# A change to a kernel

A Trainium2 kernel in raw Bass. Each change is traced through the code before it is run; then its result is given, and at the end why.

## The inputs

From the reference program:

~~~python
D_MODEL = 1024
BATCH = 1
SEQ = 512
DEPTH = 2
CHUNK = 64
D_MIX = D_MODEL
HEAD_DIM = 64
N_Q_HEADS = 8
N_KV_HEADS = 2
GQA_GROUP = N_Q_HEADS // N_KV_HEADS
D_ATTN = N_Q_HEADS * HEAD_DIM
D_KV = N_KV_HEADS * HEAD_DIM
WINDOW = 128
WINDOW_CHUNKS = WINDOW // CHUNK
ROPE_THETA = 10000.0
D_LRU = D_MIX - D_ATTN
LRU_BLOCKS = 8
LRU_BLOCK_DIM = D_LRU // LRU_BLOCKS
LRU_CONV_WIDTH = 4
LRU_C = 8.0
D_IN_PROJ = D_ATTN + 2 * D_KV + 2 * D_LRU
D_FF = 3 * D_MODEL
FFN_CONV_WIDTH = 3
N_MOD = 6
NORM_EPS = 1e-6
MASK_VALUE = -1e30
kernel_name = "hybrid_swa_sink_rglru_convffn_sandwich_adaln"
~~~

The reference program's inputs, by name, type and shape:

~~~text
x: float32 [1, 512, 1024]
c: float32 [1, 1024]
positions: int32 [1, 512]
ada_w: float32 [2, 1024, 6144]
ada_b: float32 [2, 6144]
mix_pre_g: float32 [2, 1024]
mix_post_g: float32 [2, 1024]
w_in: float32 [2, 1024, 1792]
attn_sinks: float32 [2, 8]
lru_conv_w: float32 [2, 4, 512]
lru_conv_b: float32 [2, 512]
lru_w_a: float32 [2, 8, 64, 64]
lru_b_a: float32 [2, 512]
lru_w_x: float32 [2, 8, 64, 64]
lru_b_x: float32 [2, 512]
lru_lambda: float32 [2, 512]
grp_g_attn: float32 [2, 512]
grp_g_lru: float32 [2, 512]
w_out: float32 [2, 1024, 1024]
ffn_pre_g: float32 [2, 1024]
ffn_post_g: float32 [2, 1024]
ffn_w_up: float32 [2, 1024, 6144]
ffn_conv_w: float32 [2, 3, 6144]
ffn_conv_b: float32 [2, 6144]
ffn_w_down: float32 [2, 3072, 1024]
~~~

## The kernel

This version passes the check below. Parts that the changes do not touch are left out, as marked.

~~~python
import numpy as np
import concourse.bass as bass
from concourse import mybir
from contextlib import ExitStack
P = 128
DEPTH, SEQ, D = 2, 512, 1024
CHUNK, HD, NQ, NKV = 64, 64, 8, 2
D_ATTN, D_LRU = 512, 512
DFF = 3072
EPS = 1e-6
MASK = -1e30
THETA = 10000.0
KT = D // P
AT, LT = D_ATTN // P, D_LRU // P
QT = SEQ // P
PAIRS = DFF // P
GROUPS = PAIRS // KT
PROJ = ["k"] + ["q"] * AT + ["v"] + ["x"] * LT + ["g"] * LT
NPROJ = len(PROJ)
NOUT = KT
GSTEP = 3 * KT
NCH = NPROJ + NOUT + GROUPS * GSTEP
NMOD = 6
CONVW = 4
# ... lines 25 to 52 left out
        self.sem, self.n, self.marks = sem, 0, 0
# ... lines 54 to 57 left out
GRP = 6
SLOTS_W = 6
PE_SHIFT = (1, 3, 5, 7)
SLAB = GRP * P
HALF = SEQ // 2
BACK = 2
def build(nc, A):
# ... lines 65 to 67 left out
    with ctx:
# ... lines 69 to 78 left out
        def sem(name):
            return ctx.enter_context(nc.semaphore(name))
# ... lines 81 to 84 left out
        I = sb("I", [P, 4, SEQ])
# ... lines 86 to 103 left out
        ones = sb("ones", [P, P])
        ident = sb("ident", [P, P])
        R = sb("R", [P, 4, SEQ])
# ... lines 107 to 122 left out
        ps = ctx.enter_context(nc.psum_tensor("ps", [P, 8 * SEQ], fp32))
        def bank(b, n=1):
            return ps[:, b * SEQ:(b + n) * SEQ]
        def xt(j):
            return x[:, j * SEQ:(j + 1) * SEQ]
        def yt(j):
            return y[:, j * SEQ:(j + 1) * SEQ]
# ... lines 130 to 150 left out
        RING = [n for n in range(DEPTH * NCH) if n not in SIDE]
        def ring_next(n, ahead):
            at_ = RING.index(n) + ahead
# ... lines 154 to 174 left out
        def block_pair(n, kt):
            if n < GRP:
                at_ = slice(kt * SLAB + n * P, kt * SLAB + (n + 1) * P)
# ... lines 178 to 205 left out
        last_sq = sqo[0:2]
# ... lines 207 to 211 left out
        chunk_done, half_done = sem("chunk_done"), sem("half_done")
# ... lines 213 to 225 left out
        ssq_ready, cols_ready, sd_ready = sem("ssq_ready"), sem("cols_ready"), sem("sd_ready")
        rs_ready, rb_ready = sem("rs_ready"), sem("rb_ready")
        post_summed, post_cols, post_sd = sem("post_summed"), sem("post_cols"), sem("post_sd")
        post_rs, post_rb = sem("post_rs"), sem("post_rb")
        fac_ready, last_ready, y_scaled = sem("fac_ready"), sem("last_ready"), sem("y_scaled")
        x_half, xsq_ready, x_summed = sem("x_half"), sem("xsq_ready"), sem("x_summed")
        x_cols, x_sd, x_rs, x_rb = sem("x_cols"), sem("x_sd"), sem("x_rs"), sem("x_rb")
        sq_ready, sq_used = sem("sq_ready"), sem("sq_used")
# ... lines 234 to 239 stand in the diff
        swap_ready, v_pad = sem("swap_ready"), sem("v_pad")
        gate_mm, gates_done, aT_ready, b2_ready = sem("gate_mm"), sem("gates_done"), sem("aT_ready"), sem("b2_ready")
        root_ready, gated_ready, drive_ready = sem("root_ready"), sem("gated_ready"), sem("drive_ready")
# ... lines 243 to 245 left out
        gelu_ready, l_ready, lsq_ready = sem("gelu_ready"), sem("l_ready"), sem("lsq_ready")
        out_copied = sem("out_copied")
        p_base, p_taps, p_gelu, p_mul = sem("p_base"), sem("p_taps"), sem("p_gelu"), sem("p_mul")
        pair_hi, dn_half = sem("pair_hi"), sem("dn_half")
# ... lines 250 to 257 left out
        def pair_done(l, stage, h, i):
            if h == 0:
                return half_done, halves_before(l, stage) + i + 1
            first = [0, NPROJ, FFN0, NCH - GRP][stage]
            return chunk_done, l * NCH + first + 2 * i + 2
        def pair_bank(h, i):
            return bank([[0, 1, 2, 6], [3, 4, 5, 7]][h][i])
        def part_of(h):
            return slice(h * HALF, (h + 1) * HALF)
        STAT_BANK = [0, 4]
        POST_BANK = [1, 7]
        X_BANK = [6, 7]
        def norm_half(l, k, h):
            return 2 * (2 * l + k) + h + 1
        def folded(l, k, h):
            return h == 0 or (k == 1 and l == DEPTH - 1)
# ... lines 274 to 283 left out
        def two_heads(two, w):
            first = two * 2 * SEQ + w * P
            return y[:, first:first + P]
        def turned(j, n, h):
            first = j // 2 * 2 * SEQ + h * SEQ + j % 2 * CHUNK
            step = 2 * SEQ - CHUNK if j % 2 else CHUNK
            if n == 1:
                rows = y[:, first:first + SEQ].rearrange("p (w m q) -> p w m q", w=4, m=2)
# ... lines 292 to 307 left out
        FIRST_X = PROJ.index("x")
# ... lines 309 to 341 left out
        def _(sp):
# ... lines 343 to 358 left out
            def refill(n):
# ... lines 360 to 364 left out
                else:
                    sp.wait_ge(chunk_done, ring_next(n, -SLOTS_W) + 1)
# ... lines 367 to 387 left out
            for l in range(DEPTH):
                for i in range(NCH):
# ... lines 390 to 393 left out
                    if i in (NPROJ - 1, NCH - KT - 1):
                        first = l * NCH + (NPROJ + NOUT if i == NPROJ - 1 else NCH) - 2
                        sp.wait_ge(chunk_done, l * NCH + i + 1)
# ... lines 397 to 400 left out
            for q in range(2):
                sp.wait_ge(x_half, halves + q + 1)
                sp.dma_start(out4[:, 4 * q:4 * q + 4, part_of(0)], x4[:, 4 * q:4 * q + 4, part_of(0)]).then_inc(stored, 16)
            for q in range(4):
                sp.wait_ge(x_half, halves + 2 + q + 1)
                sp.dma_start(out4[:, 2 * q:2 * q + 2, part_of(1)], x4[:, 2 * q:2 * q + 2, part_of(1)]).then_inc(stored, 16)
            sp.wait_ge(stored, 16 * 6)
        @block.gpsimd
        def _(pool):
# ... lines 410 to 425 left out
            def link(ins):
                W.mark(ins)
                pool.wait_ge(pool_self, W.n)
# ... lines 429 to 454 left out
            pool.wait_ge(o_mm, QT)
# ... lines 456 to 465 left out
        def _(act):
# ... lines 467 to 476 left out
            def sd_step(m, src, dim, groups=1):
                act.wait_ge(cols_ready, m + 1)
                nc.scalar.activation(sd8[:, 0:groups * QT], src[:, 0:groups * QT], ACT.Sqrt, bias=eps,
                                     scale=1.0 / dim).then_inc(sd_ready, 1)
            def square(l, k, s, src):
                if s >= 2 or l or k:
                    act.wait_ge(sq_used, add_no(l, k, s) - 2)
                nc.scalar.activation(sqb[add_no(l, k, s) % 2], src, ACT.Square).then_inc(sq_ready, 1)
            def post_root(l, k, h):
                at_ = slice(2 * h, 2 * h + 2)
                act.wait_ge(post_cols, norm_half(l, k, h))
                sums = bank(STAT_BANK[h])[:, 0:2]
                if k == 0:
                    nc.scalar.activation(sdp[:, at_], sums, ACT.Sqrt, scale=1.0 / D).then_inc(post_sd, 1)
# ... lines 491 to 496 left out
            def x_root(l, k, h):
                act.wait_ge(x_cols, norm_half(l, k, h))
                nc.scalar.activation(sdx[:, 2 * h:2 * h + 2], bank(STAT_BANK[h])[:, 2:4], ACT.Sqrt, bias=eps,
                                     scale=1.0 / D).then_inc(x_sd, 1)
            def hi_half(l, k, h, j):
                bias = mod[:, l * NMOD + 3, :] if k == 0 else mod[:, (l + 1) * NMOD, :]
                act.wait_ge(tmp_ready, h_ready(l, k, h, j))
                if j >= 4 and h == 0:
                    act.wait_ge(chunk_done, l * NCH + (NPROJ + NOUT if k == 0 else NCH))
                nc.scalar.activation(hH[:, j, part_of(h)], yt(j)[:, part_of(h)], ACT.Identity,
                                     bias=bias[:, j:j + 1], scale=1.0).then_inc(hi_ready, 1)
# ... lines 508 to 524 left out
            def rope_tables():
# ... lines 526 to 531 left out
                nc.scalar.activation(cosT[:, :], cosT[:, :], ACT.Identity, bias=ones[:, 0:1],
                                     scale=-2.0).then_inc(rope_ready, 1)
            for kt in range(KT):
# ... lines 535 to 540 left out
                nc.scalar.activation(hH[:, kt, :], rt(kt), ACT.Identity, bias=mod[:, 0, kt:kt + 1],
                                     scale=1.0).then_inc(hi_ready, 1)
            split_step(GRP)
            def in_swaps(l, h, i):
                if i < 2:
                    cols = slice(0, 2 * HALF)
                else:
                    cols = slice(0, HALF)
                act.wait_ge(*pair_done(l, IN_, h, i))
                if rope_no(l, h, i) > 2:
                    act.wait_ge(rope_done, rope_no(l, h, i) - 2)
                if i == 2:
                    if h == 0:
                        act.wait_ge(v_pad, l + 1)
                    nc.scalar.activation(vT[:, CHUNK + h * HALF:CHUNK + (h + 1) * HALF],
                                         pair_bank(h, i)[:, HALF:2 * HALF], ACT.Copy).then_inc(v_copied, 1)
                for q4 in range(4):
                    o = q4 ^ 1
                    last = nc.scalar.activation(swaps[rope_no(l, h, i) % 2][32 * q4:32 * q4 + 32, cols],
                                                pair_bank(h, i)[32 * o:32 * o + 32, cols], ACT.Copy)
                last.then_inc(swap_ready, 1)
            for l in range(DEPTH):
                B = l * NCH
                par_l = par[:, l, :]
                def x_bias(j):
                    act.wait_ge(chunk_done, B + FIRST_X + j + 1)
                    nc.scalar.activation(xc[:, j, :], bank(in_bank(FIRST_X + j)), ACT.Identity, bias=pcol(l, "lcb", j),
                                         scale=pcol(l, "lcw", (CONVW - 1) * LT + j)).then_inc(x_base, 1)
# ... lines 569 to 596 left out
                def decays(j):
# ... lines 598 to 601 left out
                    nc.scalar.activation(R[:, j, :], R[:, j, :], ACT.Tanh, bias=half_log,
                                         scale=half_log).then_inc(aT_ready, 1)
# ... lines 604 to 857 left out
                for g in range(GROUPS):
                    for c in range(GRP if g == 0 else 0, 2 * KT):
# ... lines 860 to 867 left out
                        act.wait_ge(chunk_done, n + 1)
                        col = g * KT + p + (c % 2) * PAIRS
                        nc.scalar.activation(
                            R[:, c % 4, :], bank(up_bank(u)), ACT.Identity,
                            bias=par_l[:, COLS["fcb"] + col:COLS["fcb"] + col + 1],
                            scale=pcol(l, "fcw", 2 * 2 * PAIRS + col)).then_inc(f_base, 1)
                        if c % 2:
                            act.wait_ge(f_mul, f_no(l, u) // 2)
                            nc.scalar.activation(mH[:, p, :], I[:, 2 + p % 2, :], ACT.Copy).then_inc(act_hi, 1)
# ... lines 877 to 882 left out
                D0 = B + down_no(GROUPS - 1, 0)
                N0 = B + NCH
                def scale(j, part):
                    if l == DEPTH - 1:
                        nc.scalar.activation(scaled[j // 4][:, j % 4, part], yt(j)[:, part], ACT.Copy,
                                             scale=fac[:, l, 3, j:j + 1]).then_inc(y_scaled, 1)
# ... lines 889 to 893 left out
                split_step(D0 + 6)
                split_step(D0 + 7)
                if l == DEPTH - 1:
                    act.wait_ge(fac_ready, 2 * l + 2)
                scale(0, slice(0, SEQ))
                scale(1, slice(0, SEQ))
                def down_squares(h, i):
                    act.wait_ge(dn_half, l * 6 + 3 * h + i + 1)
                    src = y4[:, 2 + 2 * i:4 + 2 * i, part_of(h)]
                    two = lambda t: t.rearrange("p (j t) -> p j t", j=2)
                    if i == 0:
                        nc.scalar.activation(two(sum_of[h]), src, ACT.Square)
                    elif i == 1:
                        s = 1 + h
                        act.wait_ge(sq_used, add_no(l, 1, s) - 2)
                        nc.scalar.activation(two(sqb[add_no(l, 1, s) % 2]), src, ACT.Square).then_inc(sq_ready, 1)
                    else:
                        nc.scalar.activation(two(last_sq[h]), src, ACT.Square).then_inc(last_ready, 1)
                    scale(2 + 2 * i, part_of(h))
                    scale(3 + 2 * i, part_of(h))
                split_step(N0)
                down_squares(0, 0)
                split_step(N0 + 1)
                down_squares(0, 1)
# ... lines 918 to 925 stand in the diff
                split_step(N0 + 2)
                x_squares(l, 1, 0, 0)
                split_step(N0 + 3)
# ... lines 929 to 931 left out
                hi_half(l, 1, 0, 0)
                hi_half(l, 1, 0, 1)
                down_squares(1, 2)
                hi_half(l, 1, 0, 2)
                hi_half(l, 1, 0, 3)
                hi_half(l, 1, 0, 4)
                post_root(l, 1, 1)
                hi_half(l, 1, 0, 5)
                split_step(N0 + 4)
                hi_half(l, 1, 0, 6)
                hi_half(l, 1, 0, 7)
# ... lines 943 to 957 stand in the diff
            V = Tally(dve_self)
            TT, TS, STT = nc.vector.tensor_tensor, nc.vector.tensor_scalar, nc.vector.scalar_tensor_tensor
            def self_wait():
                dve.wait_ge(dve_self, V.n)
            def link(ins):
                V.mark(ins)
                self_wait()
            def lo_chunk(n):
                if n is None or n >= DEPTH * NCH:
                    return
                dve.wait_ge(w_hi, w_no(n))
                TT(low_of(n), raw_of(n), high_of(n).bitcast(fp32), ALU.subtract).then_inc(w_lo, 1)
# ... lines 970 to 990 left out
            def factors(l, which):
# ... lines 992 to 996 left out
                elif which == 1:
                    TT(fac[:, l, which, :], m, g, ALU.mult).then_inc(fac_ready, 1)
# ... lines 999 to 1001 left out
            def add_square(l, k, s, h):
                dve.wait_ge(sq_ready, add_no(l, k, s))
                TT(sum_of[h], sum_of[h], sqb[add_no(l, k, s) % 2], ALU.add).then_inc(sq_used, 1)
                dve.wait_ge(sq_used, add_no(l, k, s))
            def all_added(l, k, h):
                if folded(l, k, h):
                    first = sum_of[h][:, 0:HALF]
# ... lines 1009 to 1012 left out
            def post_recip(l, k, h):
                dve.wait_ge(post_sd, norm_half(l, k, h))
                at_ = slice(2 * h, 2 * h + 2)
                nc.vector.reciprocal(rsp[:, at_], sdp[:, at_]).then_inc(post_rs, 1)
            def x_update(l, k, h, q):
                dve.wait_ge(post_rb, norm_half(l, k, h))
                if k == 0:
                    dve.wait_ge(out_copied, l * KT + 4 * h + 4)
                xs, ys = x4[:, 4 * q:4 * q + 4, part_of(h)], y4[:, 4 * q:4 * q + 4, part_of(h)]
                rb = bank(POST_BANK[h])[:, 0:HALF]
                final = k == 1 and l == DEPTH - 1
                if final:
                    ys = scaled[q][:, :, part_of(h)]
# ... lines 1026 to 1033 left out
                if final and h:
                    for j in range(2):
                        two = slice(2 * j, 2 * j + 2)
                        TT(xs[:, two, :], xs[:, two, :], ys[:, two, :], ALU.add).then_inc(x_half, 1)
                else:
                    TT(xs, xs, ys, ALU.add).then_inc(x_half, 1)
            def x_fold(l, k, h, q):
                dve.wait_ge(xsq_ready, 2 * (norm_half(l, k, h) - 1) + q + 1)
                TT(xsq[q][:, 0:2 * HALF], xsq[q][:, 0:2 * HALF], xsq[q][:, 2 * HALF:], ALU.add).then_inc(x_summed, 1)
            def x_recip(l, k, h):
                dve.wait_ge(x_sd, norm_half(l, k, h))
                at_ = slice(2 * h, 2 * h + 2)
                nc.vector.reciprocal(rsx[:, at_], sdx[:, at_]).then_inc(x_rs, 1)
            def tmp_half(l, k, h, j):
                gains = fac[:, l, 2, :] if k == 0 else fac[:, l + 1, 0, :]
                dve.wait_ge(x_rb, norm_half(l, k, h))
                dve.wait_ge(x_half, 2 * (norm_half(l, k, h) - 1) + j // 4 + 1)
                STT(out=yt(j)[:, part_of(h)], in0=xt(j)[:, part_of(h)], scalar=gains[:, j:j + 1],
                    in1=bank(X_BANK[h])[:, 0:HALF], op0=ALU.mult, op1=ALU.mult).then_inc(tmp_ready, 1)
            def lo_half(l, k, h, j):
                bias = mod[:, l * NMOD + 3, :] if k == 0 else mod[:, (l + 1) * NMOD, :]
                dve.wait_ge(hi_ready, h_ready(l, k, h, j))
                STT(out=hL[:, j, part_of(h)], in0=yt(j)[:, part_of(h)], scalar=bias[:, j:j + 1],
                    in1=hi_of(hL)[:, j, part_of(h)], op0=ALU.add, op1=ALU.subtract).then_inc(lo_ready, 1)
# ... lines 1058 to 1063 left out
            TT(csil, craw, ctmp, ALU.mult).then_inc(csil_ready, 1)
# ... lines 1065 to 1073 left out
            for h in range(1, 4):
                dve.wait_ge(presq_ready, h + 1)
                TT(scr[:, :], scr[:, :], presq[h], ALU.add).then_inc(presq_used, 1)
                dve.wait_ge(presq_used, h)
            TT(ssq, scr[:, 0:SEQ], scr[:, SEQ:2 * SEQ], ALU.add).then_inc(ssq_ready, 1)
# ... lines 1079 to 1082 left out
            for kt in range(KT):
# ... lines 1084 to 1088 left out
                if kt == 0:
                    dve.wait_ge(sd_ready, 1)
                    nc.vector.reciprocal(rs8[:, 0:QT], sd8[:, 0:QT]).then_inc(rs_ready, 1)
# ... lines 1092 to 1107 left out
                TT(mod[:, 0, kt:kt + 1], sums, bias_col(0, kt, 1), ALU.add).then_inc(shift_ready, 1)
                dve.wait_ge(slab_hi, kt + 1)
                TT(slab_of(wL, kt), slab_of(raw, kt), slab_of(wH, kt).bitcast(fp32), ALU.subtract).then_inc(slab_lo, 1)
# ... lines 1111 to 1119 left out
            def rope(l, h, i):
                wide = 2 if i < 2 else 1
                cols = slice(0, wide * HALF)
                r = rope_no(l, h, i)
                t1 = [scr[:, SEQ:SEQ + wide * HALF], R[:, 3, 0:wide * HALF]][r % 2]
                t2 = swaps[r % 2][:, cols]
                turn = lambda table: table[:, part_of(h)].unsqueeze(1).broadcast_to([P, wide, HALF])
                both = lambda t: t.rearrange("p (j t) -> p j t", j=wide)
                dve.wait_ge(swap_ready, r)
                V.mark(TT(both(t1), both(pair_bank(h, i)[:, cols]), turn(cosT), ALU.mult))
                link(TT(both(t2), both(t2), turn(sinT), ALU.mult))
                if i == 0:
                    TT(kd[:, CHUNK + h * HALF:CHUNK + (h + 1) * HALF], t1[:, 0:HALF], t2[:, 0:HALF], ALU.add)
                    windows = lambda t: t[:, HALF:].rearrange("p (w q) -> p w q", w=4)
                    TT(turned(0, 1, h), windows(t1), windows(t2), ALU.add).then_inc(rope_done, 1)
                elif i == 1:
                    windows = lambda t: t.rearrange("p (j w q) -> p j w q", j=2, w=4)
                    TT(turned(1, 2, h), windows(t1), windows(t2), ALU.add).then_inc(rope_done, 1)
                else:
                    windows = lambda t: t.rearrange("p (w q) -> p w q", w=4)
                    TT(turned(3, 1, h), windows(t1), windows(t2), ALU.add).then_inc(rope_done, 1)
            for l in range(DEPTH):
                B = l * NCH
# ... lines 1143 to 1151 left out
                def softmax(t):
                    m8, e8 = mx[t % 2], es[t % 2]
                    sink = par_l[:, COLS["sink"]:COLS["sink"] + NQ]
                    dve.wait_ge(s_mm, l * QT + t + 1)
# ... lines 1156 to 1162 left out
                    TT(e8, sink, m8, ALU.add).then_inc(s_sub, 1)
                def normalise(t):
                    sc = scores[t % 2].rearrange("p (s k) -> p s k", s=NQ)
                    e8, d8 = es[t % 2], den[t % 2]
                    dve.wait_ge(s_exp, l * QT + t + 1)
                    link(TT(d8, d8, e8, ALU.add))
                    link(nc.vector.reciprocal(d8, d8))
                    TT(sc, sc, d8.unsqueeze(2).broadcast_to([P, NQ, P]), ALU.mult).then_inc(p_ready, 1)
                def taps(j):
                    acc = bank(in_bank(FIRST_X + j))
                    dve.wait_ge(x_base, l * LT + j + 1)
                    for k in range(CONVW - 2, -1, -1):
                        back = CONVW - 1 - k
                        ins = STT(out=xc[:, j, back:], in0=acc[:, 0:SEQ - back],
# ... lines 1177 to 1180 left out
                    ins.then_inc(taps_done, 1)
# ... lines 1182 to 1188 left out
                def gated(j):
                    dve.wait_ge(gates_done, l * LT + j + 1)
                    STT(out=I[:, j, :], in0=I[:, j, :], scalar=1.0, in1=xc[:, j, :],
                        op0=ALU.add, op1=ALU.mult).then_inc(gated_ready, 1)
                def drive(j):
                    dve.wait_ge(root_ready, l + 1)
                    dve.wait_ge(gated_ready, l * LT + j + 1)
                    TT(I[:, j, :], I[:, j, :], R[:, j, :], ALU.mult).then_inc(drive_ready, 1)
                def scan(j):
                    dve.wait_ge(drive_ready, l * LT + j + 1)
                    nc.vector.tensor_tensor_scan(yt(AT + j), Adec[:, j, :], I[:, j, :], 0.0,
                                                 ALU.mult, ALU.add).then_inc(scan_done, 1)
                def product(j):
# ... lines 1202 to 1206 left out
                    TT(yt(AT + j), yt(AT + j), xc[:, j, :], ALU.mult).then_inc(l_ready, 1)
                def attn_low(t):
                    dve.wait_ge(attn_hi, l * QT + t + 1)
                    at_ = slice(t * P, (t + 1) * P)
                    for j in range(AT):
# ... lines 1212 to 1217 stand in the diff
                    TT(ratio, sd8[:, 0:QT], rs8[:, QT:2 * QT], ALU.mult).then_inc(rs_ready, 1)
                    V.mark(STT(out=eps_a, in0=sd8[:, 0:QT], scalar=EPS * D, in1=sd8[:, 0:QT], op0=ALU.mult, op1=ALU.mult))
                def lru_scaled(j):
                    dve.wait_ge(rb_ready, l + 2)
                    STT(out=yt(AT + j), in0=yt(AT + j), scalar=pcol(l, "g_lru", j), in1=bank(7),
                        op0=ALU.mult, op1=ALU.mult).then_inc(lru_tmp, 1)
                def lru_low(j):
                    dve.wait_ge(lru_hi, lru_no(l, j))
                    TT(mL[:, AT + j, :], yt(AT + j), mH[:, AT + j, :].bitcast(fp32), ALU.subtract).then_inc(lru_lo, 1)
                O0 = B + NPROJ
                if l == 0:
# ... lines 1229 to 1236 left out
                    rope(l, 0, 0)
                    rope(l, 0, 1)
                    mod_unit(19)
                    rope(l, 0, 2)
# ... lines 1241 to 1291 left out
                    drive(3)
                    scan(2)
                    product(1)
                    product(2)
# ... lines 1296 to 1302 stand in the diff
                    lru_scaled(1)
                    lru_scaled(2)
                    lru_scaled(3)
                    lru_low(0)
# ... lines 1307 to 1310 left out
                else:
                    rope(l, 1, 0)
# ... lines 1313 to 1316 left out
                    rope(l, 1, 1)
                    rope(l, 1, 2)
# ... lines 1319 to 1357 left out
                    scan(2)
                    lo_chunk(O0 + 4)
                    product(2)
# ... lines 1361 to 1367 stand in the diff
                    lru_scaled(2)
                    lru_low(0)
                    lru_low(1)
# ... lines 1371 to 1376 left out
                def pair_taps(h, p):
                    dve.wait_ge(p_base, l * 6 + 3 * h + p + 1)
                    at_ = h * HALF
                    for back in (1, BACK):
                        for c in (2 * p, 2 * p + 1):
                            col = p + (c % 2) * PAIRS
                            w = pcol(l, "fcw", (2 - back) * 2 * PAIRS + col)
                            buf, acc = R[:, c % 4, :], pair_bank(h, p)[:, (c % 2) * HALF:(c % 2 + 1) * HALF]
                            if h:
                                V.mark(STT(out=buf[:, at_:at_ + back], in0=edge[:, c, BACK - back:BACK], scalar=w,
                                           in1=buf[:, at_:at_ + back], op0=ALU.mult, op1=ALU.add))
                            ins = STT(out=buf[:, at_ + back:at_ + HALF], in0=acc[:, 0:HALF - back], scalar=w,
                                      in1=buf[:, at_ + back:at_ + HALF], op0=ALU.mult, op1=ALU.add)
# ... lines 1390 to 1396 left out
                    ins.then_inc(p_taps, 1)
# ... lines 1398 to 1402 left out
                def pair_low(h, p):
# ... lines 1404 to 1407 left out
                    ins = TT(mL[:, p, part_of(h)], I[:, 2 + p % 2, part_of(h)], mH[:, p, part_of(h)].bitcast(fp32),
                             ALU.subtract)
                    if h:
                        ins.then_inc(act_lo, 1)
# ... lines 1412 to 1490 left out
                for g in range(GROUPS):
                    for c in range(GRP if g == 0 else 0, 2 * KT):
# ... lines 1493 to 1497 left out
                        buf, acc = R[:, c % 4, :], bank(up_bank(u))
# ... lines 1499 to 1504 left out
                        if c % 2:
                            dve.wait_ge(f_gelu, f_no(l, u) // 2)
                            dve.wait_ge(f_taps, f_no(l, u))
                            TT(I[:, 2 + p % 2, :], I[:, p % 2, :], buf, ALU.mult).then_inc(f_mul, 1)
# ... lines 1509 to 1515 left out
                    for j in range(KT):
                        n = B + down_no(g, j)
                        dve.wait_ge(chunk_done, n + 1)
                        acc = bank(4 + j % 2)
                        if g == 0:
                            nc.vector.tensor_copy(yt(j), acc).then_inc(dn_read, 1)
                        else:
                            TT(yt(j), acc, yt(j), ALU.add).then_inc(dn_read, 1)
                        lo_chunk(ring_next(n, SLOTS_W - 1))
                        units(down_no(g, j))
                D0 = B + down_no(GROUPS - 1, 0)
                N0 = B + NCH
                last_l = l == DEPTH - 1
                def down_full(j):
                    dve.wait_ge(chunk_done, D0 + j + 1)
                    TT(yt(j), bank(4 + j % 2), yt(j), ALU.add).then_inc(dn_read, 1)
                def down_half(h, i):
                    dve.wait_ge(*pair_done(l, DOWN_, h, i))
                    ys = y4[:, 2 + 2 * i:4 + 2 * i, part_of(h)]
                    TT(ys, pair_bank(h, i).rearrange("p (j t) -> p j t", j=2), ys, ALU.add).then_inc(dn_half, 1)
                down_full(0)
                lo_chunk(D0 + 5)
                down_full(1)
                lo_chunk(D0 + 6)
                lo_chunk(D0 + 7)
                factors(l, 3)
                dve.wait_ge(sq_ready, add_no(l, 1, 0))
                TT(sum_full, sum_full, sqb[add_no(l, 1, 0) % 2], ALU.add).then_inc(sq_used, 1)
                dve.wait_ge(sq_used, add_no(l, 1, 0))
                lo_chunk(N0)
                down_half(0, 0)
                lo_chunk(N0 + 1)
                down_half(0, 1)
                add_square(l, 1, 1, 0)
                all_added(l, 1, 0)
                down_half(0, 2)
                if last_l:
                    post_recip(l, 1, 0)
                    down_half(1, 0)
                    x_update(l, 1, 0, 0)
                    down_half(1, 1)
# ... lines 1557 to 1563 stand in the diff
                    continue
                factors(l + 1, 0)
                post_recip(l, 1, 0)
                down_half(1, 0)
# ... lines 1568 to 1570 left out
                down_half(1, 1)
# ... lines 1572 to 1580 left out
                down_half(1, 2)
# ... lines 1582 to 1607 left out
                lo_half(l, 1, 1, 1)
                tmp_half(l, 1, 1, 3)
                lo_half(l, 1, 1, 2)
# ... lines 1611 to 1624 stand in the diff
            def mm(out, a, b, start, stop, **kw):
                return nc.tensor.matmul(out, a, b, start=start, stop=stop, **kw)
            def tile_products(acc, n, hi_, lo_, ready=None, midway=None):
                pe.wait_ge(w_lo, w_no(n))
                for kt in range(KT):
# ... lines 1630 to 1632 left out
                    if ready:
                        hi_sem, hi_value, lo_sem, lo_value = ready(kt)
                        pe.wait_ge(hi_sem, hi_value)
                        mm(acc, a, hi_[:, kt, :], kt == 0, False)
                        mm(acc, al, hi_[:, kt, :], False, False)
                        pe.wait_ge(lo_sem, lo_value)
                        last = mm(acc, a, lo_[:, kt, :], False, kt == KT - 1)
                        continue
                    mm(acc, a, hi_[:, kt, :], kt == 0, False)
                    mm(acc, a, lo_[:, kt, :], False, False)
                    last = mm(acc, al, hi_[:, kt, :], False, kt == KT - 1)
                last.then_inc(chunk_done, 1)
            def pair_mm(out, a, b, start, stop):
                return nc.tensor.matmul(out, a, b, start=start, stop=stop, skip_group_check=True)
            def half_products(acc, n, h, hi_, lo_, kts, opens, closes, ready=None):
                for kt in kts:
                    a, al = block_pair(n, kt)
                    first = opens and kt == kts[0]
# ... lines 1651 to 1665 left out
            def finish(last, h, c):
                if h:
                    last.then_inc(chunk_done, 1)
# ... lines 1669 to 1726 left out
            def norm_cols():
# ... lines 1728 to 1730 left out
                last.then_inc(cols_ready, 1)
            def part_mm(out, a, b, start, stop):
                return nc.tensor.matmul(out, a, b, start=start, stop=stop, skip_group_check=True)
            def half_sums(h, at_, src, opens, closes, parts=2):
                for t in range(2):
                    for g in range(parts):
                        first = g * HALF + t * P
# ... lines 1738 to 1745 left out
            def post_early(l, k, h):
                pe.wait_ge(post_summed, norm_half(l, k, h))
# ... lines 1748 to 1750 left out
                if k == 1 and not folded(l, k, h):
                    for t in range(2):
                        first = h * HALF + t * P
                        part_mm(bank(STAT_BANK[h])[:, t:t + 1], sum_full[:, first:first + P], ones[:, 0:1],
                                False, False)
            def post_final(l, k, h):
                pe.wait_ge(last_ready, norm_half(l, k, h))
                half_sums(h, 0, last_sq[h], False, True).then_inc(post_cols, 1)
            def post_spread(l, k, h):
                pe.wait_ge(post_rs, norm_half(l, k, h))
                half_spread(POST_BANK[h], h, rsp).then_inc(post_rb, 1)
            def x_early(l, k, h):
                pe.wait_ge(x_summed, 2 * norm_half(l, k, h) - 1)
                half_sums(h, 2, xsq[0], True, False)
            def x_final(l, k, h):
                pe.wait_ge(x_summed, 2 * norm_half(l, k, h))
                half_sums(h, 2, xsq[1], False, True).then_inc(x_cols, 1)
            def x_spread(l, k, h):
                pe.wait_ge(x_rs, norm_half(l, k, h))
# ... lines 1770 to 1797 left out
            for l in range(DEPTH):
                B = l * NCH
# ... lines 1800 to 1812 left out
                def values(h):
                    pe.wait_ge(v_copied, 2 * l + h + 1)
                    pe.wait_ge(rope_done, rope_no(l, h, 2) if h == 0 else rope_no(l, h, 0))
                    for w in range(4):
                        first = (4 * h + w) * CHUNK
# ... lines 1818 to 1820 left out
                def scores_mm(t):
                    pe.wait_ge(rope_done, rope_no(l, t // 2, 2))
                    if t:
                        pe.wait_ge(s_exp, l * QT + t)
                    for half in range(2):
                        w = (2 * t + half) * CHUNK
                        for two in range(AT // 2):
                            for kv in range(NKV):
                                at_, s = HD * kv, score_tile(half, kv, two)
# ... lines 1830 to 1833 left out
                def probs_transposed(t):
                    pe.wait_ge(p_ready, l * QT + t + 1)
                    if t == 0:
                        pe.wait_ge(rope_done, (l + 1) * GRP)
                    else:
                        pe.wait_ge(attn_lo, l * QT + t)
# ... lines 1840 to 1843 left out
                def outputs_mm(t):
                    pe.wait_ge(pt_copied, l * QT + t + 1)
# ... lines 1846 to 1855 left out
                def in_tile(i, part):
# ... lines 1857 to 1863 left out
                    acc = bank(in_bank(i))
# ... lines 1865 to 1869 left out
                    if part:
                        last.then_inc(chunk_done, 1)
                O0, U0 = B + NPROJ, B + FFN0
                lru_ready = lambda kt: (lru_hi, lru_no(l, kt - AT), lru_lo, lru_no(l, kt - AT))
                def attn_products(h, c):
                    if c == 0:
                        if h == 0:
                            pe.wait_ge(s_exp, (l + 1) * QT)
                            pe.wait_ge(gates_done, (l + 1) * LT)
                        pe.wait_ge(attn_hi, l * QT + 2 * h + 2)
                        pe.wait_ge(attn_lo, l * QT + 2 * h + 2)
# ... lines 1881 to 1883 left out
                def open_cols():
                    pe.wait_ge(g_copied, l * LT + LT - 1)
                    mm(bank(6)[:, 0:2 * QT], nil[:, :], nil[:, 0:2 * QT], True, False)
                def attn_cols(t, final=False):
                    pe.wait_ge(o_squared, l * QT + t + 1)
                    for j in range(AT):
                        last = mm(bank(6)[:, t:t + 1], sqo[t][:, j * P:(j + 1) * P], ones[:, 0:1], False,
                                  final and j == AT - 1)
                    if final:
                        last.then_inc(cols_ready, 1)
                def lru_cols(j, final=False):
                    pe.wait_ge(lsq_ready, l * LT + j + 1)
                    for t in range(QT):
                        last = mm(bank(6)[:, QT + t:QT + t + 1], I[:, j, t * P:(t + 1) * P], ones[:, 0:1], False,
# ... lines 1898 to 1903 stand in the diff
                    in_tile(6, 1)
                    in_tile(7, 0)
                    in_tile(7, 1)
# ... lines 1907 to 1938 left out
                    attn_products(0, 2)
                    attn_cols(1)
                    attn_products(0, 3)
# ... lines 1942 to 1954 stand in the diff
                    attn_products(1, 2)
                    attn_products(1, 3)
                    attn_products(1, 4)
                    attn_products(1, 5)
                else:
# ... lines 1960 to 1993 left out
                    attn_cols(0)
                    probs_transposed(3)
                    attn_products(0, 1)
# ... lines 1997 to 2011 stand in the diff
                    attn_products(1, 2)
                    attn_products(1, 3)
                    attn_products(1, 4)
                    attn_products(1, 5)
                for h in range(2):
                    if h:
                        post_early(l, 0, 0)
                    for c in range(GRP):
                        acc, n = pair_acc(h, c // 2, c), O0 + c
                        split = KT - 1 if h and c == 1 else AT
                        if split > AT:
                            half_products(acc, n, h, mH, mL, range(AT, split), False, False)
                            post_spread(l, 0, 0)
                        last = half_products(acc, n, h, mH, mL, range(split, KT), False, c % 2 == 1,
                                             lru_ready if h == 0 and c == 0 else None)
                        finish(last, h, c)
                        if h and c == 0:
                            post_final(l, 0, 0)
                        if h and c == GRP - 1:
                            x_early(l, 0, 0)
                    for c in range(GRP, NOUT):
                        acc, n = pair_acc(h, c // 2, c), O0 + c
# ... lines 2034 to 2076 left out
                D0 = B + down_no(GROUPS - 1, 0)
                for h in range(2):
                    for c in range(2, KT):
                        i = c // 2 - 1
                        if h == 0:
                            pe.wait_ge(w_lo, w_no(D0 + c))
                            if c == 2:
                                pe.wait_ge(f_taps, f_no(l, 2 * PAIRS - 1))
                        elif c == 4:
                            pe.wait_ge(dn_read, dn_no(l, GROUPS - 1, 1))
                        acc, n = pair_acc(h, i, c), D0 + c
                        split = KT // 2 + 1 if h and c == 2 else KT // 2
                        if h and c == 2:
                            post_early(l, 1, 0)
                        half_products(acc, n, h, mH, mL, range(split), True, False)
                        if h and c == 2:
                            post_final(l, 1, 0)
                        if h and c == 6 and l + 1 < DEPTH:
                            x_early(l, 1, 0)
                        if h and c == 7 and l + 1 < DEPTH:
                            x_spread(l, 1, 0)
                        last = half_products(acc, n, h, mH, mL, range(split, KT), False, True)
                        finish(last, h, c)
                        if h and c == 2:
                            post_spread(l, 1, 0)
                        if h and c == 6 and l + 1 < DEPTH:
                            x_final(l, 1, 0)
                if l + 1 < DEPTH:
# ... lines 2105 to 2111 stand in the diff
    return np.swapaxes(a.reshape(*a.shape[:-1], a.shape[-1] // P, P), -1, -2)
def kernel(**inputs):
    import concourse.bacc as bacc
    from concourse.bass_utils import run_bass_kernel_spmd
    a = {k: np.asarray(v) for k, v in inputs.items()}
    L = DEPTH
# ... lines 2118 to 2189 left out
~~~

## The check

Each version is built for the chip and then run in the instruction-level simulator with its race detector on. The run must end, and the outputs must be finite and agree with the reference within bounds. A version can fail by a data race, a semaphore race, a deadlock, NaN or inf, wrong values, a read of memory that it has not written, or a refusal by the build. The simulator fills memory that was never written with NaN and refuses most reads of bytes that still belong to an earlier tile.

## Change 1, to the kernel above

~~~diff
--- before.py
+++ after.py
@@ -234,6 +234,7 @@
         tmp_ready, hi_ready, lo_ready = sem("tmp_ready"), sem("hi_ready"), sem("lo_ready")
         scan_done = sem("scan_done")
         attn_hi, attn_lo = sem("attn_hi"), sem("attn_lo")
+        lru_folded = sem("lru_folded")
         lru_tmp, lru_hi, lru_lo = sem("lru_tmp"), sem("lru_hi"), sem("lru_lo")
         x_base, taps_done, rope_done = sem("x_base"), sem("taps_done"), sem("rope_done")
         v_copied, g_copied = sem("v_copied"), sem("g_copied")
@@ -918,8 +919,14 @@
                 down_squares(0, 2)
                 post_root(l, 1, 0)
                 if l == DEPTH - 1:
-                    for i in range(3):
+                    for i in range(2):
                         down_squares(1, i)
+                    for c in (KT - 2, KT - 1):
+                        at_ = (c % 2) * HALF
+                        act.wait_ge(dn_half, l * 6 + 6 + c % 2)
+                        nc.scalar.activation(last_sq[1][:, at_:at_ + HALF], yt(c)[:, part_of(1)],
+                                             ACT.Square).then_inc(last_ready, 1)
+                        scale(c, part_of(1))
                     post_root(l, 1, 1)
                     continue
                 down_squares(1, 0)
@@ -943,15 +950,11 @@
                 split_step(N0 + 5)
                 x_squares(l, 1, 1, 0)
                 x_squares(l, 1, 1, 1)
+                in_swaps(l + 1, 0, 0)
                 x_root(l, 1, 1)
-                for j in range(4):
+                for j in range(KT):
                     hi_half(l, 1, 1, j)
-                in_swaps(l + 1, 0, 0)
-                hi_half(l, 1, 1, 4)
-                hi_half(l, 1, 1, 5)
                 in_swaps(l + 1, 0, 1)
-                hi_half(l, 1, 1, 6)
-                hi_half(l, 1, 1, 7)
                 in_swaps(l + 1, 0, 2)
         @block.vector
         def _(dve):
@@ -1212,6 +1215,13 @@
                         last = STT(out=mL[:, j, at_], in0=bank(O_BANK)[:, j * P:(j + 1) * P], scalar=pcol(l, "g_attn", j),
                                    in1=mH[:, j, at_].bitcast(fp32), op0=ALU.mult, op1=ALU.subtract)
                     last.then_inc(attn_lo, 1)
+                def lru_fold(j):
+                    dve.wait_ge(lsq_ready, l * LT + j + 1)
+                    ins = TT(I[:, 0, :], I[:, 0, :], I[:, j, :], ALU.add)
+                    if j < LT - 1:
+                        link(ins)
+                    else:
+                        ins.then_inc(lru_folded, 1)
                 def ratio_step():
                     dve.wait_ge(sd_ready, l + 2)
                     link(nc.vector.reciprocal(rs8[:, 0:2 * QT], sd8[:, 0:2 * QT]))
@@ -1296,7 +1306,10 @@
                     lo_chunk(O0 + 5)
                     scan(3)
                     product(3)
+                    lru_fold(1)
                     attn_low(3)
+                    lru_fold(2)
+                    lru_fold(3)
                     ratio_step()
                     mod_unit(30)
                     lru_scaled(0)
@@ -1361,7 +1374,10 @@
                     scan(3)
                     product(3)
                     lo_chunk(O0 + 5)
+                    lru_fold(1)
                     attn_low(3)
+                    lru_fold(2)
+                    lru_fold(3)
                     ratio_step()
                     lru_scaled(0)
                     lru_scaled(1)
@@ -1557,7 +1573,10 @@
                     x_update(l, 1, 0, 1)
                     add_square(l, 1, 2, 1)
                     all_added(l, 1, 1)
-                    down_half(1, 2)
+                    for c in (KT - 2, KT - 1):
+                        dve.wait_ge(chunk_done, D0 + c + 1)
+                        ys = yt(c)[:, part_of(1)]
+                        TT(ys, pair_bank(1, 2)[:, (c % 2) * HALF:(c % 2 + 1) * HALF], ys, ALU.add).then_inc(dn_half, 1)
                     post_recip(l, 1, 1)
                     x_update(l, 1, 1, 0)
                     x_update(l, 1, 1, 1)
@@ -1611,14 +1630,14 @@
                 tmp_half(l, 1, 1, 4)
                 lo_half(l, 1, 1, 3)
                 tmp_half(l, 1, 1, 5)
-                rope(l + 1, 0, 0)
                 lo_half(l, 1, 1, 4)
                 tmp_half(l, 1, 1, 6)
                 lo_half(l, 1, 1, 5)
                 tmp_half(l, 1, 1, 7)
-                rope(l + 1, 0, 1)
                 lo_half(l, 1, 1, 6)
                 lo_half(l, 1, 1, 7)
+                rope(l + 1, 0, 0)
+                rope(l + 1, 0, 1)
                 rope(l + 1, 0, 2)
         @block.tensor
         def _(pe):
@@ -1898,6 +1917,12 @@
                                   final and t == QT - 1)
                     if final:
                         last.then_inc(cols_ready, 1)
+                def lru_total():
+                    pe.wait_ge(lru_folded, l + 1)
+                    for t in range(QT):
+                        last = mm(bank(6)[:, QT + t:QT + t + 1], I[:, 0, t * P:(t + 1) * P], ones[:, 0:1], False,
+                                  t == QT - 1)
+                    last.then_inc(cols_ready, 1)
                 if l == 0:
                     first_group()
                     in_tile(6, 0)
@@ -1942,13 +1967,10 @@
                     probs_transposed(3)
                     attn_cols(2)
                     outputs_mm(3)
-                    lru_cols(0)
                     attn_cols(3)
                     attn_products(0, 4)
-                    lru_cols(1)
                     attn_products(0, 5)
-                    lru_cols(2)
-                    lru_cols(3, True)
+                    lru_total()
                     attn_products(1, 0)
                     attn_products(1, 1)
                     norm_spread(1 + l, 7, ratio)
@@ -1997,15 +2019,12 @@
                     attn_products(0, 2)
                     attn_cols(1)
                     outputs_mm(3)
-                    lru_cols(0)
                     attn_products(0, 3)
-                    lru_cols(1)
                     attn_cols(2)
                     attn_products(0, 4)
                     attn_cols(3)
-                    lru_cols(2)
-                    lru_cols(3, True)
                     attn_products(0, 5)
+                    lru_total()
                     attn_products(1, 0)
                     norm_spread(1 + l, 7, ratio)
                     attn_products(1, 1)
@@ -2105,7 +2124,13 @@
                     next_group(B + NCH, l, 1, statistics(1))
                 else:
                     post_early(l, 1, 1)
-                    post_final(l, 1, 1)
+                    for c in range(2):
+                        pe.wait_ge(last_ready, norm_half(l, 1, 1) + c)
+                        for t in range(2):
+                            first = c * HALF + t * P
+                            last = part_mm(bank(STAT_BANK[1])[:, t:t + 1], last_sq[1][:, first:first + P],
+                                           ones[:, 0:1], False, c == 1)
+                    last.then_inc(post_cols, 1)
                     post_spread(l, 1, 1)
 def columns(a):
     a = np.asarray(a)
~~~

### Trace

1. The hunks in order.
 - New semaphore `lru_folded`.
 - ScalarE, last layer: `down_squares(1, 2)` becomes two squares of `yt(6)` and `yt(7)` into halves of `last_sq[1]`, with `last_ready` raised twice and waits on `dn_half`.
 - ScalarE, first layer: `in_swaps(l + 1, 0, 0)` moves before `x_root(l, 1, 1)`, and the other swaps move after the `hi_half` calls.
 - VectorE: `lru_fold(j)` is defined, adding `I[:, j]` into `I[:, 0]`, with calls in both layers.
 - VectorE, last layer: `down_half(1, 2)` becomes two adds that read `pair_bank(1, 2)` by halves.
 - VectorE: `rope(l + 1, 0, 0)` and `rope(l + 1, 0, 1)` move after the last `lo_half`.
 - TensorE: `lru_total()` replaces four `lru_cols` in both layers, on bank 6 columns 4 to 7.
 - TensorE, last layer: `post_final(l, 1, 1)` becomes two column sums on bank 4.

2. `dn_half` counts. For l = 1, `down_half(h, i)` brings it to 6 + 3h + i + 1, so `down_half(1, 1)` gives 11. The two new adds give 12 and 13. ScalarE waits for `l * 6 + 6 + c % 2`, which is 12 for c = 6 and 13 for c = 7. All increments come from VectorE and no later layer counts on them. This closes.

3. `last_ready` counts. `norm_half(1, 1, 1)` = 2 * 3 + 1 + 1 = 8. Seven earlier groups raised it once each, so c = 6 makes 8 and c = 7 makes 9. TensorE waits for 8 + c with c = 0, 1. The reads `first = c * HALF + t * P` cover 0, 128, then 256, 384, and the writes cover 0 to 255, then 256 to 511. The sums add into columns 0 and 1 of bank 4 without start, as the old `half_sums(h, 0, ..., False, True)` did. `post_cols` rises once, from the last matmul. TensorE matmuls complete in program order, by the Trainium skill on TensorE, so that one increment covers them all.

4. `lru_fold`. `lru_fold(1)` waits `lsq_ready >= l * LT + 2`, which covers the squares in `I[:, 0]` and `I[:, 1]`. Folds 2 and 3 wait for 3 and 4. Is `I[:, 0]` read stale by the next fold on the same engine? Folds 1 and 2 go through `link(ins)`, which marks `dve_self` and waits for it. Fold 3 raises `lru_folded`, and `lru_total` waits for l + 1. The result is the same total of squares, in the same columns, up to rounding.

5. Can folding deadlock? `lru_fold(2)` stands after `attn_low(3)`, which needs ScalarE's attention copy and so `outputs_mm(3)`. In both layers `outputs_mm(3)` precedes `lru_total` on TensorE. `attn_products(0, 5)` precedes it too, and `lo_chunk(O0 + 5)` stands before the folds on VectorE in both layers. `ratio_step` waits for `sd_ready`, reached through `cols_ready`, and the folds stand before it. No cycle is visible. Later writers of `I` on ScalarE come after its `cols_ready` wait in `sd_step`, hence after the folds.

6. Bank 6 accumulation. `open_cols` opens columns 0 to 7 with the start flag. The attention sums and `lru_total` add without start. `cols_ready` rises once per layer, on the last matmul, as before. This closes.

7. Reordered swaps and ropes. `in_swaps(l + 1, 0, 0)` waits for the pair's `half_done` and now holds back `x_root(l, 1, 1)`. TensorE's `x_spread` for h = 1 needs `x_rs`, behind that root. Whether it stands before the first pair ends depends on `next_group` and `statistics`, which are left out. The swap buffers alternate: the third swap waits for `rope_done` of the first rope, which VectorE issues without needing the third swap. The `lo_half` calls before the ropes need only the `hi_half` calls, which precede `in_swaps(l + 1, 0, 1)`. No fault is shown here.

8. The split add in the last layer. VectorE now runs `dve.wait_ge(chunk_done, D0 + c + 1)` for c = 6, then reads `pair_bank(1, 2)[:, 0:256]`. The table `[[0, 1, 2, 6], [3, 4, 5, 7]][1][2]` gives bank 5. A bank is 512 fp32, so columns 0 to 255 hold chunk 6 and 256 to 511 hold chunk 7, both in bank 5 on all partitions.

9. What does TensorE do once chunk 6 has raised `chunk_done`? In the loop with h = 1, `finish(last, h, c)` raises it at c = 6. `x_final` is skipped, because `l + 1 < DEPTH` is false. At c = 7 the `h == 0` wait and the `c == 4` wait do not apply, and the hooks at c == 2 are absent. `x_spread` is skipped. `half_products(acc, n, h, ..., range(4), True, False)` follows at once, with no printed wait on `dn_half` or on anything VectorE raises after chunk 6. The body of `half_products` is partly left out, but it receives no `ready` here.

10. Chunk 7 therefore writes the other half of bank 5 while VectorE may read the first half. The old call waited by `pair_done(1, DOWN_, 1, 2)`, whose value `l * NCH + first + 2 * 2 + 2` is the end of both chunks. That wait kept VectorE off the bank until TensorE had left it, and it is gone.

11. Do disjoint columns save it? The Trainium skill on PSUM says that a TensorE write and a VectorE read in one bank and quadrant at once raise `PSUM_COLLISION`, including at disjoint columns, and that the guard must be by bank and quadrant. Both accesses cover all four quadrants. Different columns do not close the question.

12. Could timing separate them? After chunk 5, VectorE does `down_half(1, 1)`, a four-tile update, an add of squares and `all_added`: roughly 4 µs by its per-element rate. Chunk 6 is 8 * 3 matmuls of 256 columns, about 2.6 µs warm at one pass, and chunk 7 takes as long again. The read at about 4 µs falls inside chunk 7's writes. Even if VectorE arrived later, nothing orders the read against those writes. The second read, for c = 7, waits for D0 + 8 and is safe.

13. ScalarE's `scale(6, part_of(1))` now runs while chunk 7 reads `mH` and `mL`. The allocation of `scaled` is left out, but `scale(2)` to `scale(5)` already ran beside those reads, so no fault is shown.

14. Weighing. The fold, the counts and the column sums hold. The order of `next_group` against `x_root` is unseen. The one fault in printed lines is the bank 5 read of chunk 6's half beside TensorE's writes of chunk 7. The values would be right by bytes, so the forecast rests on the check treating PSUM by bank: a PSUM bank conflict, reported as a data race.

Verdict before the run: it fails with a data race (chance of passing: 20 in 100).

### Result

The version failed with a data race.

~~~text
PsumBankConflict: PSUM bank conflict (core 0): DVE READ(ps) and the earlier PE WRITE(ps) both use PSUM bank 5, partitions 0-31, and nothing orders them: the earlier instruction is PE instruction #6200 and engine DVE is only synchronized with PE instructions through #6176.
Prior Instruction I-11603 :  PE Matmult out=[dt.float32@ps_set+2816:[[4096, 128], [1, 256]]] in=[dt.float32r@sb_mH_49_set+3840:[[4096, 128], [1, 256]], dt.float32r@sb_hL_59_set+2944:[[4096, 128], [1, 128]]] start_tensor_calc=False stop_tensor_calc=True tile_size=(128, 128) tile_position=(0, 0)  update:S[chunk_done]++1
Current Instruction I-4698 : DVE TensorTensor wait:S[chunk_done]>=187 out=[dt.float32@sb_y_51_set+3328:[[4096, 128], [1, 256]]] in=[dt.float32@ps_set+2560:[[4096, 128], [1, 256]], dt.float32@sb_y_51_set+3328:[[4096, 128], [1, 256]]] op=AluOpType.add  update:S[dn_half]++1
~~~

## Trying a fix

Steps 8 to 10 found it. DVE's `chunk_done>=187` is `D0 + 7`, D0 being 180; PE #6200, 24 matmuls after #6176, closes chunk 7 at ps+2816, bank 5. The first add must wait for 188, `D0 + KT`; both adds and both squares can stay split.

~~~diff
--- before.py
+++ after.py
@@ -1575,5 +1575,5 @@
                     all_added(l, 1, 1)
                     for c in (KT - 2, KT - 1):
-                        dve.wait_ge(chunk_done, D0 + c + 1)
+                        dve.wait_ge(chunk_done, D0 + KT)
                         ys = yt(c)[:, part_of(1)]
                         TT(ys, pair_bank(1, 2)[:, (c % 2) * HALF:(c % 2 + 1) * HALF], ys, ALU.add).then_inc(dn_half, 1)
~~~

Count 188 rises on chunk 7's last matmul, so TensorE has left bank 5 before either add reads it. `D0 + KT` equals `2 * NCH` and is reached without `dn_half`, so no cycle arises. Counts 12 and 13 of `dn_half`, and 8 and 9 of `last_ready`, stay. The remaining risk is a second fault in the last sums on bank 4 or in the split halves of `last_sq[1]`; the earlier parts of the run had passed. Chance of passing: 90 in 100.

The patched version passed the check.

The run confirms that a wait for 188 before both adds removes the report and that no second fault shows; the patched version was not run on a chip. It cures the fault and gives up the first add's overlap with chunk 7. The try's "is reached without `dn_half`" is false: at h = 1, c == 2 TensorE's `post_final(l, 1, 0)` waits for `last_ready` 7, which ScalarE raises after its wait for `dn_half` 9. VectorE raises 9 in `down_half(0, 2)`, before these adds, and no printed wait of TensorE on the way to 188 needs 12 or 13, so the wait closes no cycle. "The first add must wait for 188" is too strong: a separate bank for chunk 7, on the write and the read side, with its earlier readers waited for, would also do.

## Why change 1 failed

The rule, from the Trainium skill on PSUM, is that one bank and quadrant is the unit, so disjoint columns do not help. The old `down_half(1, 2)` protected these lines: its `pair_done` wait ended only after both chunks. By that page a real overlap on a chip raises `PSUM_COLLISION` and mostly returns wrong data to the reader, so a run on a chip can give wrong results (not run).

The trace in hindsight. The forecast was right. Steps 8 to 11 decided it, and they hold. Step 12 rests on a guess: its "roughly 4 µs" and "falls inside chunk 7's writes" are estimates that no run measured; the message shows only missing order. Step 1 is wrong in a detail that decides nothing: of the other swaps only `in_swaps(l + 1, 0, 1)` moves after the `hi_half` calls, since `in_swaps(l + 1, 0, 2)` already stood there. Steps 5 (the later writers of `I`), 7, 9 and 13 rest partly on left-out lines. The patched version keeps the folds, the split adds and sums and the reordered swaps, so its pass settles the doubts of steps 5 and 7 for the simulator's check. The message settles step 9. The pass does not settle step 13: with the patch `scale(6, part_of(1))` comes after an add that waits for 188, so it no longer runs beside chunk 7.

To carry over. When a wait on a pair of PSUM accumulators is split so that each half is read as soon as it is done, check whether both halves share a bank and quadrant; if they do, the first read needs order against the second half's matmuls, or the halves need separate banks whose earlier readers are waited for.
